# A change to a kernel

A Trainium2 kernel in raw Bass. Each change is traced through the code before it is run; then its result is given, and at the end why.

## The inputs

From the reference program:

~~~python
D_MODEL = 1024
BATCH = 1
SEQ = 256
DEPTH = 2
N_MIXERS = 3
GDN_DK = 128
GDN_DV = 128
GDN_HEADS = D_MODEL // GDN_DK
GDN_CONV = 4
GDN_CHUNK = 64
GDN_QK = GDN_HEADS * GDN_DK
GDN_V = GDN_HEADS * GDN_DV
GDN_IN = 2 * GDN_QK + 2 * GDN_V + 2 * GDN_HEADS
MOBA_DH = 128
MOBA_HEADS = D_MODEL // MOBA_DH
MOBA_BLOCK = 256
MOBA_TOPK = 3
MOBA_QBLOCK = 16
ROPE_THETA = 500000.0
ROPE_DIMS = MOBA_DH // 4
RET_DK = 256
RET_DV = 512
RET_HEADS = D_MODEL // RET_DK
RET_CHUNK = 128
XPOS_BASE = 10000.0
D_FF = ((8 * D_MODEL + 3 * 256 - 1) // (3 * 256)) * 256
DEEPNORM_ALPHA = (2 * DEPTH) ** 0.25
DEEPNORM_BETA = (8 * DEPTH) ** -0.25
LN_EPS = 1e-5
NORM_EPS = 1e-6
NEG_INF = -1e30
F32 = jnp.float32
DEPTH_2 = 1
GRID_W = 64
CTX_LEN = 256
FF_HALF = 2816
F_GROUPS = 4
F_GROUP_DIM = 128
F_WIDTH = F_GROUPS * F_GROUP_DIM
M_HEADS = 4
M_HEAD_DIM = 256
M_WIDTH = M_HEADS * M_HEAD_DIM
CONV_K = 3
CHUNK = 128
N_ADA = 9
EPS = 1e-6
COL_F = 0
COL_Q = COL_F + F_WIDTH
def setup_inputs(seed=0):
    out = dict(first_inputs(seed))
    for name, value in second_inputs(seed + 1).items():
        if name != "x":
            out[name + "_2"] = value
    return out
def setup_inputs(seed=0):
    import zlib
    import numpy as np
    out = dict(_drawn_inputs(seed))
    spreads = {}
    factors = {'a_norm_g': 21.558, 'conv_b_2': 40.029, 'head_g_2': 4.151}
    for name, (base, spread) in spreads.items():
        noise = np.random.default_rng([zlib.crc32(name.encode()), seed]).standard_normal(out[name].shape)
        drawn = base * np.exp(spread * noise) if base else spread * noise
        out[name] = jnp.asarray(drawn.astype(out[name].dtype))
    for name, factor in factors.items():
        out[name] = (out[name] * factor).astype(out[name].dtype)
    return out
~~~

## The kernel

This version passes the check below. Parts that the changes do not touch are left out, as marked.

~~~python
from contextlib import ExitStack
import numpy as np
import concourse.bass as bass
from concourse import mybir
F32 = mybir.dt.float32
F32R = mybir.dt.float32r
ALU = mybir.AluOpType
ACT = mybir.ActivationFunctionType
AX = mybir.AxisListType.X
P = 128
T = 256
TT = T // P
D = 1024
KD = D // P
# ... lines 15 to 19 left out
CC = 256
# ... lines 21 to 23 left out
M_HEADS = 4
MD = 256
# ... lines 26 to 28 left out
TAKES_OVER = {
    "gate_diag": ("diag_a", 4), "gate_row": ("diag_b", 4),
# ... lines 31 to 39 stand in the diff
    "cell": ("g_hi", 4), "kw": ("g_lo", 4), "ones_col": ("o_ps", 4), "cell_ps": ("osq", 4),
    "w_diff": ("osum", 4), "s_t": ("omean", 4), "cm_ps": ("orn", 4), "hden": ("clev", 24),
    "nq": ("norms", 2), "hneg": ("squares", 8),
# ... lines 43 to 48 left out
COL_F, COL_Q, COL_K, COL_V, COL_O, COL_GATES = 0, 512, 1536, 2560, 3584, 4608
COL_BR = COL_GATES + 4 * M_HEADS
# ... lines 51 to 57 left out
def shape_tables():
# ... lines 59 to 71 left out
    rope = np.stack([np.cos(ang), np.sin(ang)], 1).reshape(TT, P, 2, half)
# ... lines 73 to 79 stand in the diff
    table = np.zeros((P, N_TABLE), np.float32)
    for name, (at, width) in TABLES.items():
# ... lines 82 to 88 left out
    def __init__(self, name, n, kind, src, k=KD, evicted=None, own=None):
        self.name, self.n, self.kind, self.src, self.k = name, n, kind, src, k
        self.evicted, self.own = evicted, own
        self.cut, self.bank, self.last_in, self.before = [0] * n, [0] * n, [None] * n, 0
def walk(q, body, only=None):
# ... lines 94 to 98 left out
def build(nc, A, out):
# ... lines 100 to 106 left out
    ah = sb("ah", [P, KD, T], F32R)
    al = sb("al", [P, KD, T], F32R)
    x0 = sb("x0", [P, TT, D])
# ... lines 110 to 121 left out
    def at(name, kb, shape, dt=F32):
        size = int(np.prod(shape[1:])) * 4
        assert kb * 1024 + size <= ARENA * 1024, name
        return nc.alloc_sbuf_tensor_at(name, shape, dt, offset=base + int(kb * 1024))
    g_raw = at("g_raw", 51, [P, KD, 16])
    def tab(name, *dims):
        off, width = TABLES[name]
        ap = table[:, off:off + width]
        return ap.rearrange("p (a b) -> p a b", a=dims[0]) if dims else ap
    xn = at("xn", 66, [P, TT, D])
    tadd = at("tadd", 74, [P, 2, 512])
    ps = [ctx.enter_context(nc.psum_tensor(f"ps{n}", [P, 512], F32)) for n in range(8)]
    def bank(n, a):
        return ps[n][:, :].rearrange("p (a b) -> p a b", a=a)
    taken_cols = [0]
    def sm(width):
        a = small[:, taken_cols[0]:taken_cols[0] + width]
        taken_cols[0] += width
        assert taken_cols[0] <= N_SMALL
        return a
    sems = {}
    def S(name, value=None):
        old, ended = TAKES_OVER.get(name, (name, 0))
        if old not in sems:
            sems[old] = ctx.enter_context(nc.semaphore(old))
        return sems[old] if value is None else (sems[old], value + ended)
# ... lines 148 to 192 left out
    segs = {}
# ... lines 194 to 222 left out
        segs[q.name] = q
# ... lines 224 to 250 left out
    def evicted(name, j):
        q = segs[name]
        return S(q.evicted, q.before + j + 1)
# ... lines 254 to 265 left out
    def used(name, j):
        return S("used", segs[name].cut[j] + 1)
# ... lines 268 to 303 left out
    def products(pe, out_ap, pairs):
        last = None
        n = len(pairs)
        for i, (a, b) in enumerate(pairs):
            last = pe.matmul(out_ap, a, b, start=(i == 0), stop=(i == n - 1))
        return last
    def stream_pe(pe, name, xh, xl, more=lambda j: None, turn=None, only=None, ready=lambda j, tt: None):
        q = segs[name]
        def body(j, c, b):
# ... lines 313 to 357 left out
            if turn and j == 0:
# ... lines 359 to 366 left out
                last.then_inc(S("used"), 1)
                more(j)
                return
            for f in range(2):
                pairs = []
# ... lines 372 to 379 left out
                last = products(pe, ps[b][:, f * CC:f * CC + CC], pairs)
            last.then_inc(S("used"), 1)
            more(j)
        walk(q, body, only)
    ident, ones = tab("ident"), tab("ones")
# ... lines 385 to 391 stand in the diff
        [("a_conv", A["a_conv"][0].rearrange("j (r c) -> (j r) c", c=P), 96),
# ... lines 393 to 409 left out
        for name, _, n in members:
# ... lines 411 to 413 left out
    def col(name, i=0, n=1):
        g, r, _ = where[name]
        return cols[:, g, bass.ds(i + r, n)]
    def load_first(act):
        act.dma_start(table[:, 0:P], A["table"][:, 0:P]).then_inc(S("ident_in"), 16)
        for tt in range(TT):
            act.dma_start(x0[:, tt, :], A["x"][0, tt * P:tt * P + P, :]).then_inc(S(f"x_in{tt}"), 16)
    def load_params(act):
        for g, members in enumerate(groups):
            for name, src, n in members:
                r = where[name][1]
# ... lines 425 to 434 stand in the diff
        pe.wait_ge(*S("tables_in", 16))
        pe.wait_ge(*S("params_in", 16 * N_PARAM_DMA))
        for g in range(4):
            n = GROUP_ROWS[g]
            last = pe.transpose(ps[3][:, g * P:g * P + n], prow[0:n, g, :], ident[0:n, 0:n])
# ... lines 440 to 463 left out
        tt, kh = b // 2, b % 2
        return buf[:, 4 * kh:4 * kh + 4, tt * P:tt * P + P]
    def turn_act(act, n, last_of=None):
        for b in range(4):
            if n:
                act.wait_ge(*S("shifted", 4 * (n - 1) + b + 1))
                src = turn_buf(n, b)
            else:
                act.wait_ge(*S("turned", b + 1))
                src = bank(4 + b, 4)
# ... lines 474 to 477 left out
    def turn_buf(n, b):
        buf = turn4[:, b, :] if n in (1, 2, 3, 8) else xn[:, b // 2, 512 * (b % 2):512 * (b % 2) + 512] if n == 7 \
            else tadd[:, b % 2, :]
        return buf.rearrange("p (a b) -> p a b", a=4)
    def turn_dve(dve, n, scale=None):
        deep = 4 if n in (1, 2, 3, 7, 8) else 2
        def lo(b):
# ... lines 485 to 544 left out
        for tt in range(TT):
# ... lines 546 to 552 left out
        for tt in range(TT):
# ... lines 554 to 561 left out
        for tt in range(TT):
# ... lines 563 to 646 left out
    deca = at("deca", 32, [P, 2, HG, P])
# ... lines 648 to 652 left out
    erow = at("erow", 76, [P, HG, P])
# ... lines 654 to 657 left out
    wlev = x1f[:, 0:1024].rearrange("p (g a b) -> p g a b", g=2, a=HG)
    clev = x1f[:, 1024:2048].rearrange("p (g a b) -> p g a b", g=2, a=HG)
    gbf = gb[:, :, :].rearrange("p t d -> p (t d)")
    decl = gbf[:, 1024:2048].rearrange("p (n a b) -> p n a b", n=2, a=HG)
# ... lines 662 to 671 left out
    def heads(g):
        return slice(HG * g, HG * g + HG)
    def over(mask):
        return mask.unsqueeze(1).to_broadcast([P, HG, P])
    def per_head(c):
        return c.unsqueeze(2).to_broadcast([P, HG, P])
# ... lines 678 to 707 stand in the diff
                for tt in range(TT):
                    pe.matmul(ps[7][:, 128 + 16 * tt:136 + 16 * tt], tab("uf"), g_g[:, tt, :],
                              start=True, stop=True)
                    last = pe.matmul(ps[7][:, 136 + 16 * tt:144 + 16 * tt], ones, g_g[:, tt, :],
# ... lines 712 to 723 left out
    def gdn_gates_act(act):
        act.wait_ge(*S("params_in", 16 * N_PARAM_DMA))
        act.activation(g_ea, a_log, ACT.Exp).then_inc(S("exp_a"), 1)
        act.wait_ge(*S("ba", 2))
        act.activation(bexp, ba[:, :, 0:8], ACT.Exp, scale=-1.0).then_inc(S("exp_b"), 1)
        act.activation(g_exp, g_exp, ACT.Exp, scale=-1.0).then_inc(S("exp_s"), 1)
        act.wait_ge(*S("exp_b", 1))
        act.activation(lnb, bexp, ACT.Ln, bias=1.0).then_inc(S("ln_b"), 1)
        act.wait_ge(*S("exp_s", 1))
        act.activation(g_ln, g_exp, ACT.Ln, bias=1.0).then_inc(S("ln_s"), 1)
# ... lines 734 to 736 left out
        dve.tensor_scalar(negr[:, :], tab("uf"), -1.0, float(2 ** 100), ALU.add, ALU.mult)\
# ... lines 738 to 828 left out
        cum, total = g_cum[:, :, 0:8], g_cum[:, :, 8:16]
# ... lines 830 to 850 left out
        tt, g = n // 2, n % 2
# ... lines 852 to 892 left out
        tt, g = n // 2, n % 2
# ... lines 894 to 898 left out
        for sem, full, used_, buf, row in (("decl", "row_b", "low", decl, row_b),
                                           ("deca", "row_am", "att", deca, row_a)):
# ... lines 901 to 906 left out
        tt, g = n // 2, n % 2
# ... lines 908 to 928 left out
        tt, g = n // 2, n % 2
# ... lines 930 to 1105 left out
        tt, g = n // 2, n % 2
# ... lines 1107 to 1110 left out
        tt, g = n // 2, n % 2
# ... lines 1112 to 1184 left out
        for tt in range(TT):
# ... lines 1186 to 1217 left out
        for tt in range(TT):
# ... lines 1219 to 1250 left out
        for tt in range(TT):
# ... lines 1252 to 1292 left out
        for tt in range(TT):
# ... lines 1294 to 1444 left out
    MODS = [(1, 1, 0, 0), (1, 4, 3, 2), (0, 1, 0, 0), (0, 4, 3, 2), (0, 7, 6, 4)]
# ... lines 1446 to 1498 left out
        dst = ada[:, 8 * part:8 * part + 8, :].rearrange("p (i f) w -> p f i w", f=2)
        bias = col("b_ada", 8 * part, 8).rearrange("p (i f) -> p f i", f=2)
        src = ada_bank(part)[:, 256:512].rearrange("p (f i w) -> p f i w", f=2, i=4)[:, :, :, 0:2]
# ... lines 1502 to 1505 left out
        for i, (w, scale, _, g) in enumerate(MODS):
# ... lines 1507 to 1521 left out
        w, _, shift, _ = MODS[i]
# ... lines 1523 to 1525 left out
        buf = g_diag[:, :] if n < 2 else xn[:, 0, :]
# ... lines 1527 to 1570 left out
        for tt in range(TT):
# ... lines 1572 to 1581 left out
                pool.tensor_tensor(x[:, tt, :], x[:, tt, :], xn[:, tt, :], ALU.add).then_inc(S("res"), 1)
    def res_dve(dve, n, x=None):
        dve.wait_ge(*S("gate_row", 2 * n + 2))
        for tt in range(TT):
# ... lines 1586 to 1598 left out
                dve.tensor_tensor(x[:, tt, :], x[:, tt, :], xn[:, tt, :], ALU.add).then_inc(S("res"), 1)
    def rms_act(act, n, x, sem, count, step=1):
        if n == 0:
            act.wait_ge(*S("ln_done", 6))
            act.wait_ge(*S("turned", 16))
        for tt in range(TT):
            act.wait_ge(*S(sem, count + step * tt))
            act.activation(xn[:, tt, :], x[:, tt, :], ACT.Square, accum_out=rms_ss[:, tt:tt + 1])\
               .then_inc(S("rms_sq"), 1)
    def rms_pool(pool, n):
        for tt in range(TT):
            c = rms_ss[:, tt:tt + 1]
            pool.wait_ge(*S("rms_sq", 2 * n + tt + 1))
            pool.tensor_scalar(c, c, 1.0 / D, EPS, ALU.mult, ALU.add).then_inc(S("rms_mean"), 1)
            pool.wait_ge(*S("rms_mean", 2 * n + tt + 1))
            pool.tensor_tensor(c, c, half_neg[:, 0:1], ALU.pow).then_inc(S("rms_rn"), 1)
    def rms_dve(dve, n, x):
        for tt in range(TT):
            dve.wait_ge(*S("rms_rn", 2 * n + tt + 1))
            dve.tensor_scalar(xn[:, tt, :], x[:, tt, :], rms_ss[:, tt:tt + 1], None, ALU.mult)\
               .then_inc(S("rows_ready"), 1)
    def ffn_banks(tt, h):
        return ps[4 + 2 * tt + h][:, :]
    NH, W1 = M_HEADS, MD + 1
    kt = at("kt", 0, [P, KD, T])
    k_tok = at("k_tok", 8, [P, TT, D])
    v_aug = at("v_aug", 16, [P, TT, NH, W1])
    qt = at("qt", 25.125, [P, KD, T])
    hsum = at("hsum", 33.125, [P, TT, NH, MD])
    tap_x = at("tap_x", 41.125, [P, RING, 2 * T])
# ... lines 1629 to 1643 stand in the diff
    TAP_COL = {"c_k": 8, "l_k": 8, "l_q": 0}
    def conv_act(act, name, dst, more=lambda j: None):
        q, n = segs[name], CONVS[name]
        def silu(j):
            act.wait_ge(*S("taps3", 6 * (4 * n + j) + 6))
            slot = j % RING
            act.activation(dst[:, 2 * j:2 * j + 2, :].rearrange("p a t -> p (a t)"),
                           tap_y[:, slot, :], ACT.Silu).then_inc(S("conv3"), 1)
        for j in range(q.n):
            c = q.cut[j]
            slot, b = j % RING, q.bank[j]
            act.wait_ge(*S("used", c + 1))
            wait_from(act, *S("taps3", 6 * (4 * n + j - RING) + 6))
            for f in range(2):
                act.activation(tap_x[:, slot, T * f:T * f + T], ps[b][:, T * f:T * f + T],
                               ACT.Identity, bias=col("b_in", IN_COL[name] + 2 * j + f))\
                   .then_inc(S("tap_in" if f == 0 else "taken_a"), 1)
            if j:
                silu(j - 1)
            cut_ahead(act, c)
            more(j)
        silu(q.n - 1)
    def conv_dve(dve, name, more=lambda j: None):
        q, n = segs[name], CONVS[name]
        for j in range(q.n):
            c = q.cut[j]
            slot, i0 = j % RING, 6 * (4 * n + j)
            dve.wait_ge(*evicted(name, j))
            dve.wait_ge(*S("tap_in", 4 * n + j + 1))
            wait_from(dve, *S("conv3", 4 * n + j - RING + 1))
            k = TAP_COL[name] + 2 * j
            x = [tap_x[:, slot, T * f:T * f + T] for f in range(2)]
            y = [tap_y[:, slot, T * f:T * f + T] for f in range(2)]
            for f in range(2):
                dve.tensor_scalar(y[f], x[f], col("conv_w", 16 + k + f), col("conv_b", k + f),
                                  ALU.mult, ALU.add).then_inc(S("taps3"), 1)
            for f in range(2):
                dve.wait_ge(*S("taps3", i0 + f + 1))
                dve.scalar_tensor_tensor(y[f][:, 1:T], x[f][:, 0:T - 1], col("conv_w", k + f),
                                         y[f][:, 1:T], ALU.mult, ALU.add).then_inc(S("taps3"), 1)
            for f in range(2):
                dve.wait_ge(*S("taps3", i0 + f + 3))
                dve.scalar_tensor_tensor(y[f][:, 0:T - 1], x[f][:, 1:T], col("conv_w", 32 + k + f),
                                         y[f][:, 0:T - 1], ALU.mult, ALU.add).then_inc(S("taps3"), 1)
            cut_ahead(dve, c)
            more(j)
    def values_dve(dve, name, more=lambda j: None):
        q = segs[name]
        dve.wait_ge(*S("vrow_in", 16))
        for j in range(q.n):
            c = q.cut[j]
            if j % 2:
                dve.wait_ge(*S("used", c + 1))
                if name == "l_v":
                    dve.wait_ge(*S("cell_ps", 4 * j + 4))
                row = gb[:, 1, 512 * (j // 2):512 * (j // 2) + 512].rearrange("p (a b) -> p a b", a=2)
                for tt in range(TT):
                    dve.tensor_tensor(v_aug[:, tt, j - 1:j + 1, 0:MD], bank(q.bank[j - 1 + tt], 2), row,
                                      ALU.add).then_inc(S("taken_d"), 1)
# ... lines 1703 to 1821 stand in the diff
            if b == 0:
# ... lines 1823 to 1834 left out
    def update_pe(pe, u):
        h = u // 2
# ... lines 1837 to 1844 stand in the diff
            i = 2 * u + tt
            pe.wait_ge(*S("kw", i + 1))
            for kk in range(2):
                last = pe.matmul(ps[4 + 2 * (u % 2) + kk][:, 0:W1], kw[i % 2][:, kk * P:kk * P + P],
                                 v_aug[:, tt, h, :], start=(tt == 0), stop=(tt == 1))
            last.then_inc(S("cell_ps"), 1)
    def update_act(act, u):
        h, d = u // 2, u % 2
# ... lines 1853 to 1863 stand in the diff
        for kk in range(2):
            dve.tensor_copy(cell[:, d, h, kk, :], ps[4 + 2 * (u % 2) + kk][:, 0:W1]).then_inc(S("cell"), 1)
    def piece(t, i):
        return ((0, t, 6), (1, t, 7), (1 - t, 1 - t, 2))[i]
    def mask_dve(dve):
        dve.wait_ge(*S("row_am", 4))
        dve.wait_ge(*S("row_b", 4))
        dve.tensor_scalar(identr[:, :], ident, -1.0, None, ALU.mult).then_inc(S("m_mask"), 1)
    def cm_pe(pe, t):
        tile = slice(t * P, t * P + P)
        pe.wait_ge(*S("m_scan", 4))
        pe.wait_ge(*S("m_mask", 1))
        if t == 0:
            pe.wait_ge(*S("cell", 16))
            pe.wait_ge(*evicted("l_q", 3))
        for i in range(3):
            d, _, b = piece(t, i)
            wait_from(pe, *S("w_exp", 12 * (t - 1) + 4 * i + 4))
            if t and i < 2:
                pe.wait_ge(*S(("nq", "num")[i], 4))
            if i < 2:
# ... lines 1885 to 1897 stand in the diff
        for b, k in ((4, t), (5, 1 - t)):
            for h in range(NH):
                for kk in range(2):
                    last = pe.matmul(bank(b, NH)[:, h, :], kt[:, 2 * h + kk, k * P:k * P + P],
# ... lines 1902 to 1914 stand in the diff
            dve.wait_ge(*S("w_exp", 12 * t + 4 * i + 4))
            dve.scalar_tensor_tensor(s_t(t, i), bank(5 if i == 2 else 4, NH), MD ** -0.5, s_t(t, i),
                                     ALU.mult, ALU.mult).then_inc(S("s_t"), 1)
    def part_banks(h):
        return ((0, 1), (6, 7))[h % 2]
    def part_pe(pe, t, d):
# ... lines 1921 to 1927 stand in the diff
            q_bank, v_bank = part_banks(h)
            wait_from(pe, *S("nq", i - 1))
            if h == 1:
                pe.wait_ge(*S("w_exp", (8, 20, 20, 20)[2 * t + d]))
# ... lines 1932 to 1942 left out
    def part_act(act, t, d):
        for h in range(NH):
# ... lines 1945 to 1951 stand in the diff
        for h in range(NH):
            dve.wait_ge(*S("sv_ps", 4 * s + h + 1))
            dve.wait_ge(*S("nq", 4 * s + h + 1))
# ... lines 1955 to 1961 stand in the diff
        dve.reciprocal(den, den).then_inc(S("hrec"), 1)
# ... lines 1963 to 1984 left out
    def lat_in_act(act, name, j):
        dst = xft if name == "l_f" else sig_o
        c, b = segs[name].cut[j], segs[name].bank[j]
        act.wait_ge(*S("used", c + 1))
        for f in range(2):
            act.activation(dst[:, 2 * j + f, :], ps[b][:, T * f:T * f + T], ACT.Identity,
                           bias=col("b_in", (0 if name == "l_f" else 28) + 2 * j + f))\
               .then_inc(S("sig_first" if f == 0 else "taken_a"), 1)
    def gates_act(act):
# ... lines 1994 to 1996 left out
        for j in range(q.n):
            c = q.cut[j]
            act.wait_ge(*S("used", c + 1))
            for f in range(2):
                act.activation(sig_b[:, 2 * j + f, :], ps[q.bank[j]][:, T * f:T * f + T], ACT.Sigmoid,
                               bias=col("b_br", 2 * j + f))\
# ... lines 2003 to 2135 left out
    def skip_cuts(eng, name, only=None):
# ... lines 2137 to 2139 left out
    def _(sp):
        load_stream(sp)
    @block.tensor
    def _(pe):
# ... lines 2144 to 2166 left out
        ffn_pe(pe, 2, gate=0, down_turn=5)
# ... lines 2168 to 2179 stand in the diff
            if j == 3:
                k_tok_pe(pe, (2, 3))
        stream_pe(pe, "c_v", ah, al, context_rows)
# ... lines 2183 to 2185 left out
        def updates(todo):
# ... lines 2187 to 2200 stand in the diff
        part_pe(pe, 0, 0)
        stream_pe(pe, "l_o", ah, al, only=[0])
# ... lines 2203 to 2210 left out
        pe.wait_ge(*S("w_exp", 24))
# ... lines 2212 to 2218 left out
    def _(act):
# ... lines 2220 to 2249 left out
        def second_rows(e, j):
# ... lines 2251 to 2255 left out
            small_weight_load(e, 1, w_in, COL_GATES)
        ffn_act(act, 2, gate=0, up_work=second_rows, down_work=lambda e: turn_act(e, 5, "up2"))
        res_act(act, segs["down2"])
# ... lines 2259 to 2266 stand in the diff
                cut_ahead(act, c)
            if j == 1:
                m_rows_act(act, 0)
# ... lines 2270 to 2279 left out
        def keys_and_gates(j):
# ... lines 2281 to 2286 stand in the diff
            cut_ahead(act, c)
# ... lines 2288 to 2294 stand in the diff
        lat_in_act(act, "l_f", 1)
# ... lines 2296 to 2319 left out
        for tt in range(TT):
            for h in range(2):
                act.wait_ge(*S("res_half", 2 * tt + h + 1))
                half = slice(512 * h, 512 * h + 512)
                act.dma_start(out[tt * P:tt * P + P, half], x0[:, tt, half]).then_inc(S("out_done"), 16)
# ... lines 2325 to 2333 stand in the diff
        ln_rows(dve, 0)
# ... lines 2335 to 2359 left out
        def second_rows_dve(e, j):
# ... lines 2361 to 2377 stand in the diff
        turn_dve(dve, 7, mod_scale(3))
        update_dve(dve, 0)
        update_dve(dve, 1)
# ... lines 2381 to 2394 stand in the diff
        cut_ahead(dve, segs["l_o"].cut[0])
# ... lines 2396 to 2412 left out
    def _(pool):
# ... lines 2414 to 2434 left out
        res_pool(pool, 0, x1)
# ... lines 2436 to 2441 stand in the diff
        turn_pool(pool, 7, mod_shift(3))
# ... lines 2443 to 2457 left out
    A = {name: nc.dram_tensor("in_" + name, v.shape, F32, kind="ExternalInput").ap()
         for name, v in arrays.items()}
# ... lines 2460 to 2463 left out
~~~

## The check

Each version is built for the chip and then run in the instruction-level simulator with its race detector on. The run must end, and the outputs must be finite and agree with the reference within bounds. A version can fail by a data race, a semaphore race, a deadlock, NaN or inf, wrong values, a read of memory that it has not written, or a refusal by the build. The simulator fills memory that was never written with NaN and refuses most reads of bytes that still belong to an earlier tile.

## Change 1, to the kernel above

~~~diff
--- before.py
+++ after.py
@@ -31,9 +31,9 @@
     "gate_ps": ("qk_ps", 4), "res_scaled": ("vbeta", 4), "res_sq": ("kdg", 4),
     "res_a": ("kv_ps", 4), "res_rn": ("low", 4), "res": ("row_a", 2), "rms_sq": ("row_b", 4),
     "rms_mean": ("att", 4), "rms_rn": ("inv0", 4), "taps3": ("inv0_ps", 4), "conv3": ("invcopy", 4),
-    "m_gate": ("clev0", 4), "m_soft": ("w_ps", 24), "m_log": ("wlev", 24),
-    "m_exp": ("twt_ps", 24), "m_rows_ps": ("invup", 20), "m_rows": ("invtup", 24),
-    "m_first": ("row_am", 4), "m_next": ("decl", 16), "m_scan": ("deca", 16), "m_nlast": ("erow", 2),
+    "m_f": ("clev0", 4), "m_soft": ("w_ps", 24), "m_log": ("wlev", 24),
+    "m_exp": ("twt_ps", 24), "m_r": ("invup", 20), "m_cum": ("invtup", 24),
+    "m_gw": ("row_am", 4), "m_next": ("decl", 16), "m_scan": ("deca", 16), "m_nlast": ("erow", 2),
     "m_ddiff": ("qdec", 2), "m_mt": ("u_ps", 2), "m_dec": ("u", 2), "m_dd": ("s_ps", 2),
     "m_cols_ps": ("st", 2), "m_cols": ("wt_ps", 2), "m_cols0": ("wt", 2), "m_wk": ("v_ps", 2),
     "m_a": ("vnew", 2), "m_em": ("onorm", 4), "k_tok": ("ot_ps", 4), "k_tok_ps": ("gated", 4),
@@ -73,7 +73,7 @@
     t["rope"] = rope.transpose(1, 0, 2, 3).reshape(P, 64)
     sel = np.zeros((P, 4, P))
     for h in range(4):
-        sel[h, h] = 1
+        sel[h, h] = sel[32 + h, h] = 1
     t["sel"] = sel.reshape(P, 4 * P)
     th = 2 * np.pi * (i[:, None] * i[None, :] % P) / P
     t["cd"], t["nsd"] = np.cos(th) / np.sqrt(P), -np.sin(th) / np.sqrt(P)
@@ -385,7 +385,7 @@
     eps_col = sm(1)
     half_neg = sm(32)
     a_log, dt_bias = sm(8), sm(8)
-    gate_bias = sm(16)
+    gate_bias = sm(1)
     two = lambda v, n: v.rearrange("(r c) -> r c", c=P)[0:n]
     b_in = A["b_in_2"][0]
     groups = [
@@ -425,10 +425,18 @@
                 act.dma_start(prow[r:r + n, g, :], src).then_inc(S("params_in"), 16)
         act.dma_start(a_log, A["a_a_log"].broadcast_to([P, 8])).then_inc(S("params_in"), 16)
         act.dma_start(dt_bias, A["a_dt_bias"].broadcast_to([P, 8])).then_inc(S("params_in"), 16)
-        act.dma_start(gate_bias, A["b_in_2"][:, COL_GATES:COL_BR].broadcast_to([P, 16]))\
-           .then_inc(S("params_in"), 16)
+        act.wait_ge(*S("bias_zero", 2))
+        for d in range(2):
+            for c in range(2):
+                row, at_ = 64 * c + 32 * d, COL_GATES + 8 * d + 4 * c
+                act.dma_start(gate_bias[row:row + 4, :],
+                              A["b_in_2"][0, at_:at_ + 4].rearrange("(h o) -> h o", o=1))\
+                   .then_inc(S("params_in"), 16)
         act.dma_start(table[:, P:N_TABLE], A["table"][:, P:N_TABLE]).then_inc(S("tables_in"), 16)
-    N_PARAM_DMA = sum(len(m) for m in groups) + 3
+    N_PARAM_DMA = sum(len(m) for m in groups) + 6
+    def setup_dve(dve):
+        dve.memset(gate_bias[0:64, :], 0.0).then_inc(S("bias_zero"), 1)
+        dve.memset(gate_bias[64:128, :], 64.0).then_inc(S("bias_zero"), 1)
     def setup_pool(pool):
         pool.memset(half_neg, -0.5).then_inc(S("powers"), 1)
     def params_pe(pe):
@@ -678,30 +686,28 @@
     def small_weight_load(act, n, w, off):
         act.dma_start(g_raw[:, :, :], w.rearrange("(k p) n -> p k n", p=P)[:, :, off:off + 16])\
            .then_inc(S("gates_in"), 16)
-    def small_weight_cut(dve, n):
-        dve.wait_ge(*S("gates_in", 16 * (n + 1)))
+    def small_weight_cut(dve):
+        dve.wait_ge(*S("gates_in", 16))
         dve.tensor_copy(swh[:, :, :], g_raw[:, :, :]).then_inc(S("gates_cut"), 1)
-        dve.wait_ge(*S("gates_cut", 2 * n + 1))
+        dve.wait_ge(*S("gates_cut", 1))
         dve.tensor_tensor(swl[:, :, :], g_raw[:, :, :], swh[:, :, :].bitcast(F32), ALU.subtract)\
            .then_inc(S("gates_cut"), 1)
-    def gates_pe(pe, n, out_bank):
-        pe.wait_ge(*S("gates_cut", min(2 * n + 2, 4)))
-        if n == 1:
-            pe.wait_ge(*S("gate_row", 4))
+    def gates_pe(pe):
+        pe.wait_ge(*S("gates_cut", 2))
         for tt in range(TT):
             pairs = []
             c = slice(tt * P, tt * P + P)
             for k in range(KD):
                 pairs += [(ah[:, k, c], swh[:, k, :]), (ah[:, k, c], swl[:, k, :]),
                           (al[:, k, c], swh[:, k, :])]
-            last = products(pe, ps[out_bank][:, 16 * tt:16 * tt + 16], pairs)
+            last = products(pe, ps[7][:, 16 * tt:16 * tt + 16], pairs)
         last.then_inc(S("gates_ps"), 1)
     def gdn_in_pe(pe):
         pe.wait_ge(*S("act_lo", 4))
         def more(j):
             if j == 0:
                 params_pe(pe)
-                gates_pe(pe, 0, 7)
+                gates_pe(pe)
             if j == 2:
                 pe.wait_ge(*S("g", 1))
                 pe.wait_ge(*S("ba", 1))
@@ -1629,15 +1635,15 @@
     tap_y = at("tap_y", 33.125, [P, RING, 2 * T])
     kw = [at(f"kw{i}", (24.0625, 63.25)[i], [P, MD]) for i in range(2)]
     cell = at("cell", 47.125, [P, 2, NH, 2, W1])
-    m_r0, m_cm0, m_a, m_r1, m_s1, m_cm1 = (at(f"m_row{kb}_{i}", kb, [P, 2, T])
-                                           for i, kb in enumerate((74, 76, 39.125, 72, 74, 76)))
+    gwh, gwl = at("gwh", 25.125, [P, KD, P], F32R), at("gwl", 29.125, [P, KD, P], F32R)
+    m_sp, m_s, m_r, m_cm = ([at(f"m_row{n}{kb}", kb, [P, T]) for n, kb in enumerate(kbs)]
+                            for kbs in ((74, 72), (75, 73), (76, 74), (77, 76)))
+    m_a = at("m_a", 77, [P, T])
     w_buf = [at(f"w_buf{kb}", kb, [P, 512]) for kb in (8, 10, 12, 14, 72, 74)]
     m_nq = at("m_nq", 63.25, [P, NH, W1])
-    m_gate = sm(32).rearrange("p (t d c h) -> p t d c h", t=2, d=2, c=2)
-    m_sp, m_mx = (sm(16).rearrange("p (t d h) -> p t d h", t=2, d=2) for _ in range(2))
-    m_state, m_zero, m_nlast = sm(2), sm(2), sm(2)
-    m_wkc = sm(16).rearrange("p (d t h) -> p d t h", d=2, t=2)
-    m_col = sm(48).rearrange("p (d t c h) -> p d t c h", d=2, t=2, c=3)
+    m_state, m_zero, m_nlast = sm(1), sm(1), sm(1)
+    m_wkc = sm(16).rearrange("p (t d h) -> p t d h", t=2, d=2)
+    m_col = sm(48).rearrange("p (c t d h) -> p c t d h", c=3, t=2, d=2)
     m_den = sm(8).rearrange("p (s h) -> p s h", s=2)
     CONVS = {"c_k": 0, "l_k": 1, "l_q": 2}
     IN_COL = {"c_k": 12, "l_k": 12, "l_q": 4}
@@ -1703,119 +1709,114 @@
             if name == "l_v" or j < 3:
                 cut_ahead(dve, c)
             more(j)
-    def m_gates_dve(dve, n):
-        dve.wait_ge(*S("gates_ps", n + 2))
-        flat_g = m_gate.rearrange("p t d c h -> p t (d c h)")
-        dve.tensor_tensor(flat_g, ps[3][:, 0:32].rearrange("p (t c) -> p t c", t=2),
-                          gate_bias.unsqueeze(1).to_broadcast([P, 2, 16]), ALU.add)\
-           .then_inc(S("m_gate"), 1)
-        dve.wait_ge(*S("m_gate", n + 1))
-        f = m_gate[:, :, :, 1, :]
-        dve.tensor_scalar(m_mx, f, -1.0, 0.0, ALU.mult, ALU.max).then_inc(S("m_soft"), 1)
-        dve.tensor_scalar(m_sp, f, -1.0, None, ALU.mult).then_inc(S("m_soft"), 1)
-        dve.wait_ge(*S("m_soft", 4 * n + 2))
-        dve.tensor_tensor(m_sp, m_sp, f, ALU.max).then_inc(S("m_soft"), 1)
+    ROWS = slice(0, 36)
+    DIRS = (slice(0, 32), slice(32, 36))
+    def gate_weights_pool(pool):
+        pool.wait_ge(*used("down3", segs["down3"].n - 1))
+        pool.memset(gwh[:, :, :].bitcast(F32), 0.0).then_inc(S("gw_zero"), 1)
+        pool.memset(gwl[:, :, :].bitcast(F32), 0.0).then_inc(S("gw_zero"), 1)
+    def gate_weights_dve(dve):
+        dve.wait_ge(*S("gates_in", 32))
+        dve.wait_ge(*S("gw_zero", 2))
+        w = g_raw[:, :, :].rearrange("p k (d c h) -> p k d c h", d=2, c=2)
+        hi, lo = (g[:, :, :].rearrange("p k (c d r) -> p k d c r", c=2, d=2) for g in (gwh, gwl))
+        for c in range(2):
+            dve.tensor_copy(hi[:, :, :, c, 0:4], w[:, :, :, c, :]).then_inc(S("m_gw"), 1)
+        for c in range(2):
+            dve.wait_ge(*S("m_gw", c + 1))
+            dve.tensor_tensor(lo[:, :, :, c, 0:4], w[:, :, :, c, :], hi[:, :, :, c, 0:4].bitcast(F32), ALU.subtract)\
+               .then_inc(S("m_gw"), 1)
+    def m_gates_pe(pe, n):
+        pe.wait_ge(*S("m_gw", 4))
+        if n == 0:
+            pe.wait_ge(*S("gate_row", 4))
+        pairs = []
+        for k in range(KD):
+            pairs += [(gwh[:, k, 0:100], ah[:, k, :]), (gwh[:, k, 0:100], al[:, k, :]), (gwl[:, k, 0:100], ah[:, k, :])]
+        products(pe, ps[3][0:100, 0:T], pairs).then_inc(S("gates_ps"), 1)
+    def m_gates_act(act, n):
+        act.wait_ge(*S("gates_ps", n + 2))
+        act.activation(m_sp[n][ROWS, :], ps[3][64:100, 0:T], ACT.Identity, bias=gate_bias[64:100, :])\
+           .then_inc(S("m_f"), 1)
+        act.activation(m_r[n][ROWS, :], ps[3][ROWS, 0:T], ACT.Identity, bias=gate_bias[ROWS, :])\
+           .then_inc(S("m_f"), 1)
+    def m_size_dve(dve, n):
+        f, least = m_sp[n][ROWS, :], m_s[n][ROWS, :]
+        dve.wait_ge(*S("m_f", 2 * n + 2))
+        dve.tensor_scalar(least, f, 0.0, None, ALU.min).then_inc(S("m_soft"), 1)
+        dve.wait_ge(*S("m_soft", 3 * n + 1))
+        dve.scalar_tensor_tensor(f, least, -2.0, f, ALU.mult, ALU.add).then_inc(S("m_soft"), 1)
+    def m_soft_act(act, n):
+        f = m_sp[n][ROWS, :]
+        act.wait_ge(*S("m_soft", 3 * n + 2))
+        act.activation(f, f, ACT.Exp, scale=-1.0).then_inc(S("m_exp"), 1)
+        act.wait_ge(*S("m_exp", n + 1))
+        act.activation(f, f, ACT.Ln, bias=1.0).then_inc(S("m_log"), 1)
+    def along(buf, d):
+        a = buf[DIRS[d], :]
+        return a[:, ::-1] if d else a
+    def m_rows_dve(dve, n):
+        sp, cum, r, cm = m_sp[n], m_s[n], m_r[n], m_cm[n]
+        if n == 0:
+            for buf in (m_zero, m_nlast, m_state):
+                dve.memset(buf[ROWS, :], 0.0).then_inc(S("m_zeros"), 1)
         dve.wait_ge(*S("m_log", n + 1))
-        dve.tensor_tensor(m_sp, m_sp, m_mx, ALU.add).then_inc(S("m_soft"), 1)
-    def m_gates_act(act, n):
-        act.wait_ge(*S("m_soft", 4 * n + 3))
-        act.activation(m_sp, m_sp, ACT.Exp, scale=-1.0).then_inc(S("m_exp"), 1)
-        act.wait_ge(*S("m_exp", n + 1))
-        act.activation(m_sp, m_sp, ACT.Ln, bias=1.0).then_inc(S("m_log"), 1)
-    def front(d):
-        return d
-    def row(buf, d):
-        return buf[0:4, d, :]
-    def m_rows_pe(pe, n):
-        pe.wait_ge(*S("m_soft", 4 * n + 4))
-        if n == 0:
-            pe.wait_ge(*S("res_scaled", 8))
-        else:
-            pe.wait_ge(*S("cell", 16))
+        dve.tensor_tensor(sp[ROWS, :], sp[ROWS, :], cum[ROWS, :], ALU.subtract).then_inc(S("m_soft"), 1)
+        dve.wait_ge(*S("m_soft", 3 * n + 3))
+        dve.wait_ge(*S("m_zeros", 3))
         for d in range(2):
-            u = tab("uf" if d == 0 else "ub")
-            for tt in range(TT):
-                o = ps[4][0:4, T * d + P * tt:T * d + P * tt + P]
-                pe.matmul(o, m_gate[:, tt, d, 0, :], ident, start=(d == tt == 0), stop=False)
-                if tt != front(d):
-                    pe.matmul(o, m_sp[:, front(d), d, :], ones, start=False, stop=False)
-                pe.matmul(o, m_sp[:, tt, d, :], u, start=False, stop=(d == tt == 1))
+            dve.tensor_tensor_scan(along(cum, d), along(sp, d), along(sp, d), m_zero[DIRS[d], :], ALU.add, ALU.max)\
+               .then_inc(S("m_cum"), 1)
+        dve.wait_ge(*S("m_cum", 2 * n + 2))
+        dve.tensor_tensor(r[ROWS, :], r[ROWS, :], cum[ROWS, :], ALU.add).then_inc(S("m_r"), 1)
+        dve.wait_ge(*S("m_r", n + 1))
+        if n:
+            dve.wait_ge(*S("m_next", 2))
         for d in range(2):
-            u = tab("uf" if d == 0 else "ub")
-            for tt in range(TT):
-                if n == 0:
-                    last = pe.matmul(ps[5][0:4, d:d + 1], m_sp[:, tt, d, :], ones[:, 0:1],
-                                     start=(tt == 0), stop=(tt == 1))
-                else:
-                    o = ps[5][0:4, T * d + P * tt:T * d + P * tt + P]
-                    if tt != front(d):
-                        pe.matmul(o, m_sp[:, front(d), d, :], ones, start=(d == tt == 0), stop=False)
-                    last = pe.matmul(o, m_sp[:, tt, d, :], u, start=(d == tt == 0), stop=(d == tt == 1))
-        last.then_inc(S("m_rows_ps"), 1)
-    def m_rows_dve(dve, n):
-        r, cm, init = ((m_r0, m_cm0, m_zero), (m_r1, m_cm1, m_state))[n]
-        dve.wait_ge(*S("m_rows_ps", n + 1))
-        dve.tensor_copy(r[0:4, :, :].rearrange("p d t -> p (d t)"), ps[4][0:4, :]).then_inc(S("m_rows"), 1)
-        if n == 0:
-            dve.memset(m_zero[0:4, :], 0.0).then_inc(S("m_first"), 1)
-            dve.wait_ge(*S("m_first", 1))
-        else:
-            dve.tensor_copy(m_s1[0:4, :, :].rearrange("p d t -> p (d t)"), ps[5][0:4, :])\
-               .then_inc(S("m_rows"), 1)
-            dve.wait_ge(*S("m_next", 2))
-        dve.wait_ge(*S("m_rows", 1 if n == 0 else 3))
-        for d in range(2):
-            a, b = row(r, d), row(cm, d)
-            if d:
-                a, b = a[:, ::-1], b[:, ::-1]
-            dve.tensor_tensor_scan(b, a, a, init[0:4, d:d + 1], ALU.max, ALU.max).then_inc(S("m_scan"), 1)
+            init = (m_zero, m_state)[n]
+            dve.tensor_tensor_scan(along(cm, d), along(r, d), along(r, d), init[DIRS[d], :], ALU.max, ALU.max)\
+               .then_inc(S("m_scan"), 1)
         dve.wait_ge(*S("m_scan", 2 * n + 2))
         if n == 0:
             for d in range(2):
-                last = cm[0:4, d, (T - 1, 0)[d]:(T, 1)[d]]
-                dve.tensor_scalar(m_nlast[0:4, d:d + 1], last, -1.0, None, ALU.mult).then_inc(S("m_nlast"), 1)
-                dve.tensor_tensor(m_state[0:4, d:d + 1], last, ps[5][0:4, d:d + 1], ALU.subtract)\
-                   .then_inc(S("m_next"), 1)
+                p, t = slice(32 * d, 32 * d + 4), slice((T - 1, 0)[d], (T, 1)[d])
+                dve.tensor_scalar(m_nlast[p, :], cm[p, t], -1.0, None, ALU.mult).then_inc(S("m_nlast"), 1)
+                dve.tensor_tensor(m_state[p, :], cm[p, t], cum[p, t], ALU.subtract).then_inc(S("m_next"), 1)
         else:
-            dve.tensor_tensor(m_s1[0:4, :, :], m_cm1[0:4, :, :], m_s1[0:4, :, :], ALU.subtract)\
-               .then_inc(S("m_mt"), 1)
+            dve.tensor_tensor(cum[ROWS, :], cm[ROWS, :], cum[ROWS, :], ALU.subtract).then_inc(S("m_mt"), 1)
     def m_rows_act(act, n):
         if n == 0:
             act.wait_ge(*S("m_nlast", 2))
-            for d in range(2):
-                act.activation(row(m_r0, d), row(m_r0, d), ACT.Exp, bias=m_nlast[0:4, d:d + 1])\
-                   .then_inc(S("m_wk"), 1)
+            act.activation(m_r[0][ROWS, :], m_r[0][ROWS, :], ACT.Exp, bias=m_nlast[ROWS, :]).then_inc(S("m_wk"), 1)
             return
         act.wait_ge(*S("m_scan", 4))
-        for d in range(2):
-            act.activation(row(m_a, d), row(m_cm1, d), ACT.Exp, scale=-1.0, bias=m_state[0:4, d:d + 1])\
-               .then_inc(S("m_a"), 1)
+        act.activation(m_a[ROWS, :], m_cm[1][ROWS, :], ACT.Exp, scale=-1.0, bias=m_state[ROWS, :])\
+           .then_inc(S("m_a"), 1)
         act.wait_ge(*S("m_mt", 1))
-        act.activation(m_s1[0:4, :, :], m_s1[0:4, :, :], ACT.Exp, scale=-1.0).then_inc(S("m_em"), 1)
+        act.activation(m_s[1][ROWS, :], m_s[1][ROWS, :], ACT.Exp, scale=-1.0).then_inc(S("m_em"), 1)
     def m_cols_pe(pe, n):
         if n == 0:
-            pe.wait_ge(*S("m_wk", 2))
-            out_, kinds = ps[4], [m_r0]
+            pe.wait_ge(*S("m_wk", 1))
+            pe.wait_ge(*S("res_scaled", 8))
+            kinds = [m_r[0]]
         else:
-            pe.wait_ge(*S("m_a", 2))
+            pe.wait_ge(*S("m_a", 1))
             pe.wait_ge(*S("m_em", 1))
-            pe.wait_ge(*evicted("l_q", 3))
-            out_, kinds = ps[1], [m_r1, m_a, m_s1]
-        for d in range(2):
+            pe.wait_ge(*S("cell", 16))
+            kinds = [m_r[1], m_a, m_s[1]]
+        for c, buf in enumerate(kinds):
             for tt in range(TT):
-                for c, buf in enumerate(kinds):
-                    at_ = ((d * 2 + tt) * len(kinds) + c) * 4
-                    last = pe.matmul(out_[:, at_:at_ + 4], buf[0:4, d, tt * P:tt * P + P], ident[0:4, 0:4],
-                                     start=True, stop=True)
+                at_ = 36 * (TT * c + tt)
+                last = pe.matmul(ps[4][:, at_:at_ + 36], buf[ROWS, tt * P:tt * P + P], ident[ROWS, 0:36],
+                                 start=True, stop=True)
         last.then_inc(S("m_cols_ps"), 1)
     def m_cols_dve(dve, n):
         dve.wait_ge(*S("m_cols_ps", n + 1))
-        if n == 0:
-            dve.tensor_copy(m_wkc, ps[4][:, 0:16].rearrange("p (d t h) -> p d t h", d=2, t=2))\
-               .then_inc(S("m_cols"), 1)
-        else:
-            dve.tensor_copy(m_col, ps[1][:, 0:48].rearrange("p (d t c h) -> p d t c h", d=2, t=2, c=3))\
-               .then_inc(S("m_cols"), 1)
+        for c in range((1, 3)[n]):
+            dst = m_wkc if n == 0 else m_col[:, c, :, :, :]
+            for d in range(2):
+                src = ps[4][:, 72 * c:72 * c + 72].rearrange("p (t r) -> p t r", t=TT)[:, :, 32 * d:32 * d + 4]
+                dve.tensor_copy(dst[:, :, d, :], src).then_inc(S("m_cols"), 1)
     def k_tok_pe(pe, blocks):
         for b in blocks:
             tt, kh = b // 2, b % 2
@@ -1837,8 +1838,7 @@
         if u == 0:
             pe.wait_ge(*evicted("c_v", 3))
             pe.wait_ge(*S("ones_col", 1))
-            pe.wait_ge(*S("m_cols", 1))
-            pe.wait_ge(*S("m_next", 2))
+            pe.wait_ge(*S("m_cols", 2))
             pe.wait_ge(*S("k_tok", 4))
         wait_from(pe, *S("cell", 2 * (u - 1)))
         for tt in range(TT):
@@ -1853,11 +1853,11 @@
         for tt in range(TT):
             i = 2 * u + tt
             if i == 0:
-                act.wait_ge(*S("m_cols", 1))
+                act.wait_ge(*S("m_cols", 2))
                 act.wait_ge(*S("k_tok", 4))
             wait_from(act, *S("cell_ps", i - 1))
             act.activation(kw[i % 2][:, :], k_tok[:, tt, h * MD:h * MD + MD], ACT.Copy,
-                           scale=m_wkc[:, d, tt, h:h + 1]).then_inc(S("kw"), 1)
+                           scale=m_wkc[:, tt, d, h:h + 1]).then_inc(S("kw"), 1)
     def update_dve(dve, u):
         h, d = u // 2, u % 2
         dve.wait_ge(*S("cell_ps", 2 * u + 2))
@@ -1885,13 +1885,13 @@
                 left, right = ((identr, negr), (negr, identr))[d]
                 pe.matmul(bank(b, NH), left[:, :], over(right[:, :]), start=True, stop=False)
             for h in range(NH):
-                last = pe.matmul(bank(b, NH)[:, h, :], tab("sel", 4)[0:4, h, :], m_cm1[0:4, d, tile],
+                last = pe.matmul(bank(b, NH)[:, h, :], tab("sel", 4)[32 * d:32 * d + 4, h, :], m_cm[1][32 * d:32 * d + 4, tile],
                                  start=(i == 2 and h == 0), stop=(h == NH - 1))
             last.then_inc(S("cm_ps"), 1)
     def st_pe(pe, t):
         if t == 0:
             pe.wait_ge(*S("conv3", 12))
-            pe.wait_ge(*S("m_rows", 3))
+            pe.wait_ge(*S("m_cols", 8))
             pe.wait_ge(*S("cell", 16))
         else:
             pe.wait_ge(*S("s_t", 3))
@@ -1902,13 +1902,13 @@
                                      qt[:, 2 * h + kk, t * P:t * P + P], start=(kk == 0), stop=(kk == 1))
         last.then_inc(S("st_ps"), 1)
     def weights_act(act, t):
-        act.wait_ge(*S("m_cols", 2))
+        act.wait_ge(*S("m_cols", 8))
         for i in range(3):
             d, k, b = piece(t, i)
             act.wait_ge(*S("cm_ps", 3 * t + i + 1))
             for h in range(NH):
                 act.activation(s_t(t, i)[:, h, :], bank(b, NH)[:, h, :], ACT.Exp, scale=-1.0,
-                               bias=m_col[:, d, k, 0, h:h + 1]).then_inc(S("w_exp"), 1)
+                               bias=m_col[:, 0, k, d, h:h + 1]).then_inc(S("w_exp"), 1)
     def weights_dve(dve, t):
         dve.wait_ge(*S("st_ps", t + 1))
         for i in range(3):
@@ -1921,7 +1921,7 @@
         tile = slice(t * P, t * P + P)
         other = d == 1 - t
         pe.wait_ge(*S("cell", 16))
-        pe.wait_ge(*S("m_cols", 2))
+        pe.wait_ge(*S("m_cols", 8))
         pe.wait_ge(*evicted("l_v", 3))
         for h in range(NH):
             i = 4 * (2 * t + d) + h
@@ -1945,7 +1945,7 @@
             i = 4 * (2 * t + d) + h
             act.wait_ge(*S("qc_ps", i + 1))
             wait_from(act, *S("hout", i - 3))
-            act.activation(m_nq[:, h, :], ps[part_banks(h)[0]][:, 0:W1], ACT.Copy, scale=m_col[:, d, t, 1, h:h + 1])\
+            act.activation(m_nq[:, h, :], ps[part_banks(h)[0]][:, 0:W1], ACT.Copy, scale=m_col[:, 1, t, d, h:h + 1])\
                .then_inc(S("nq"), 1)
     def part_dve(dve, t, d):
         s = 2 * t + d
@@ -1955,7 +1955,7 @@
             dve.tensor_tensor(m_nq[:, h, :], m_nq[:, h, :], ps[part_banks(h)[1]][:, 0:W1], ALU.add).then_inc(S("num"), 1)
         den, n = m_den[:, s % 2, :], m_nq[:, :, MD]
         dve.wait_ge(*S("num", 4 * s + 4))
-        dve.scalar_tensor_tensor(den, n, -1.0, m_col[:, d, t, 2, :], ALU.mult, ALU.max).then_inc(S("hneg"), 1)
+        dve.scalar_tensor_tensor(den, n, -1.0, m_col[:, 2, t, d, :], ALU.mult, ALU.max).then_inc(S("hneg"), 1)
         dve.wait_ge(*S("hneg", s + 1))
         dve.tensor_tensor(den, den, n, ALU.max).then_inc(S("hden"), 1)
         dve.wait_ge(*S("hden", s + 1))
@@ -2168,12 +2168,9 @@
         pe.wait_ge(*S("act_lo", 24))
         ffn_pe(pe, 3, gate=1, down_turn=6)
         pe.wait_ge(*S("act_lo", 28))
-        gates_pe(pe, 1, 3)
-        stream_pe(pe, "c_k", ah, al)
-        pe.wait_ge(*S("m_gate", 1))
+        stream_pe(pe, "c_k", ah, al, lambda j: m_gates_pe(pe, 0) if j == 1 else None)
+        pe.wait_ge(*S("m_f", 2))
         def context_rows(j):
-            if j == 0:
-                m_rows_pe(pe, 0)
             if j == 2:
                 m_cols_pe(pe, 0)
                 k_tok_pe(pe, (0, 1))
@@ -2187,14 +2184,13 @@
             return lambda j: update_pe(pe, todo[j]) if j in todo else None
         def keys_and_gates(j):
             if j == 1:
-                gates_pe(pe, 2, 3)
+                m_gates_pe(pe, 1)
             updates({0: 2, 1: 3, 3: 4})(j)
         stream_pe(pe, "l_k", ah, al, keys_and_gates, turn=7)
-        pe.wait_ge(*S("m_gate", 2))
+        pe.wait_ge(*S("m_f", 4))
         stream_pe(pe, "l_v", ah, al, updates({0: 5, 1: 6, 2: 7}))
-        stream_pe(pe, "l_q", ah, al, lambda j: m_rows_pe(pe, 1) if j == 0 else None)
+        stream_pe(pe, "l_q", ah, al, lambda j: m_cols_pe(pe, 1) if j == 1 else None)
         stream_pe(pe, "l_f", ah, al, only=[0])
-        m_cols_pe(pe, 1)
         st_pe(pe, 0)
         cm_pe(pe, 0)
         stream_pe(pe, "l_f", ah, al, only=[1])
@@ -2259,8 +2255,13 @@
         ffn_act(act, 3, gate=1, up_work=lambda e, j: rms_act(e, 2, x1, "res", 1) if j == UP_AT else None,
                 down_work=lambda e: turn_act(e, 6, "up3"))
         res_act(act, segs["down3"])
-        m_gates_act(act, 0)
-        conv_act(act, "c_k", kt, lambda j: rms_act(act, 3, x0, "res", 3) if j == 2 else None)
+        def context_gates(j):
+            if j == 1:
+                m_gates_act(act, 0)
+            if j == 2:
+                m_soft_act(act, 0)
+                rms_act(act, 3, x0, "res", 3)
+        conv_act(act, "c_k", kt, context_gates)
         q = segs["c_v"]
         def context_rows(j, c, b):
             if j < 3:
@@ -2281,6 +2282,8 @@
             if j == 1:
                 m_gates_act(act, 1)
             else:
+                if j == 2:
+                    m_soft_act(act, 1)
                 update_act(act, {0: 3, 2: 4, 3: 5}[j])
         conv_act(act, "l_k", kt, keys_and_gates)
         def value_cuts(j, c, b):
@@ -2288,7 +2291,7 @@
             if j < 2:
                 update_act(act, 6 + j)
         walk(segs["l_v"], value_cuts)
-        conv_act(act, "l_q", qt, lambda j: m_rows_act(act, 1) if j == 2 else None)
+        conv_act(act, "l_q", qt, lambda j: m_rows_act(act, 1) if j == 0 else None)
         lat_in_act(act, "l_f", 0)
         cut_ahead(act, segs["l_f"].cut[0])
         weights_act(act, 0)
@@ -2325,9 +2328,10 @@
         act.wait_ge(*S("out_done", 64))
     @block.vector
     def _(dve):
+        setup_dve(dve)
         turn_dve(dve, 0)
         start_cuts(dve)
-        small_weight_cut(dve, 0)
+        small_weight_cut(dve)
         gdn_in_dve(dve)
         gdn_dve(dve)
         ln_sums_of_out(dve, 0, segs["g_out"])
@@ -2361,17 +2365,21 @@
             if j != UP_AT:
                 return
             rms_dve(e, 1, x0)
-            small_weight_cut(e, 1)
         ffn_dve(dve, 2, up_work=second_rows_dve, down_work=lambda e: turn_dve(e, 5, mod_scale(2)))
         res_dve(dve, 0)
         ffn_dve(dve, 3, up_work=lambda e, j: rms_dve(e, 2, x1) if j == UP_AT else None, down_work=lambda e: turn_dve(e, 6, mod_scale(1)))
-        m_gates_dve(dve, 0)
+        gate_weights_dve(dve)
         mask_dve(dve)
         res_dve(dve, 1)
-        conv_dve(dve, "c_k", lambda j: rms_dve(dve, 3, x0) if j == 2 else None)
+        def context_gates_dve(j):
+            if j == 1:
+                m_size_dve(dve, 0)
+            if j == 2:
+                rms_dve(dve, 3, x0)
+            if j == 3:
+                m_rows_dve(dve, 0)
+        conv_dve(dve, "c_k", context_gates_dve)
         def context_rows_dve(j):
-            if j == 0:
-                m_rows_dve(dve, 0)
             if j == 2:
                 m_cols_dve(dve, 0)
         values_dve(dve, "c_v", context_rows_dve)
@@ -2381,14 +2389,15 @@
         cut_ahead(dve, segs["c_v"].cut[3])
         def cells_and_gates(j):
             if j == 1:
-                m_gates_dve(dve, 1)
+                m_size_dve(dve, 1)
             if j:
                 update_dve(dve, j + 1)
+            if j == 3:
+                m_rows_dve(dve, 1)
         conv_dve(dve, "l_k", cells_and_gates)
         values_dve(dve, "l_v", lambda j: update_dve(dve, 5 + j) if j < 3 else None)
-        conv_dve(dve, "l_q", lambda j: m_rows_dve(dve, 1) if j == 1 else None)
+        conv_dve(dve, "l_q", lambda j: m_cols_dve(dve, 1) if j == 2 else None)
         cut_ahead(dve, segs["l_f"].cut[0])
-        m_cols_dve(dve, 1)
         weights_dve(dve, 0)
         part_dve(dve, 0, 0)
         cut_ahead(dve, segs["l_f"].cut[1])
@@ -2436,6 +2445,7 @@
         gate_rows_pool(pool, 1)
         rms_pool(pool, 2)
         turn_pool(pool, 6, mod_shift(1))
+        gate_weights_pool(pool)
         res_pool(pool, 1, x0)
         rms_pool(pool, 3)
         ones_pool(pool)
~~~

### Trace

1. Hunks in order.
- TAKES_OVER: `m_f`, `m_r`, `m_cum`, `m_gw` replace `m_gate`, `m_rows_ps`, `m_rows`, `m_first` with the same old semaphores and bases.
- Table `sel`: second copy at rows 32..35.
- `gate_bias` becomes one column; two DVE memsets, four DMAs, `bias_zero`, N_PARAM_DMA +6.
- `small_weight_cut` and `gates_pe` lose their index.
- Arena: `gwh` 25.125, `gwl` 29.125; row buffers at 72..78; small columns reshaped.
- Gate path rewritten: pool zeroing (`gw_zero`), DVE weight split, PE into `ps[3][0:100]`, ACT, DVE scans, `m_zeros`, column transposes through `ps[4]`.
- `update_*`, `st_pe`, `weights_act`, `part_*`: new `m_cols` counts and `m_col` order; `cm_pe`: `sel` and `m_cm` operands at partitions `32 * d`.
- Engine programs: the calls move among c_k, c_v, l_k, l_q.

2. Setup. DVE memsets rows 0:64 to 0.0 and 64:128 to 64.0, two increments. SP waits `bias_zero` 2 before the DMAs. Rows written are 0:4, 32:36, 64:68, 96:100, from columns COL_GATES + 8d + 4c, matching the w layout (d c h). The count was two broadcasts plus one; it is now two plus four, so +6. `setup_dve` is first on DVE and waits for nothing, so no cycle forms.

3. Weights. Each of `gwh`, `gwl` has 8*128*4 = 4096 bytes: 25.125..29.125 and 29.125..33.125. `kw[0]` ends at 25.0625 and `tap_y` begins at 33.125. `qt` covers both. Its first write is silu(0) of l_q on ACT, after ACT has waited `gates_ps` 3, which completes the last PE read. Before: the pool waits `used("down3", last)`, so the down products are over. Apart from `deca` at 32, what else lived in 25..33 stands in omitted lines.

4. Split. Column 64c+32d+r: `hi[:, :, :, c, 0:4]` is [P,8,2,4], and so is `w[:, :, :, c, :]`; three free dimensions each. `m_gw` goes 1, 2 for the copies, and subtract c waits c+1, in order on DVE. PE waits 4. The pool zeros are waited for with `gw_zero` 2, so columns 4..31 and their like are written zeros. Does `g_raw` at 51 survive until after down3? It used to be read during ffn 2; now it must hold through ffn 3. `cell`, 47.125..63.1875, covers it but is written much later on the same DVE. Ffn buffers are in omitted lines; nothing printed writes there.

5. Semaphore question: `m_gw` shares `row_am`, and `mask_dve` then waits `row_am` 4 after values 5..8. The first four belong to the GDN phase, long ordered before. `row_b` shows the same form: `rms_sq` has already raised it before that wait, and the value only grows. A wait for 4 is met by the old increments, before any `m_gw`. No ambiguity found.

6. Deadlock around down3. DVE in `gate_weights_dve` waits for pool; pool waits for PE's last down3 product; the DVE cuts for it precede in `ffn_dve(3)`. The earlier code waited here for `gates_ps` 2, which lay behind down3 too. It closes.

7. Gates on PE: `gwh[:, k, 0:100]` gives M=100, N=256, one bank, start on the first of 24 products. Bank 3 for n=0: `gate_row` 4 is waited; the reader is ACT, and PE waits `m_f` 2 before c_v. For n=1, l_k's first block has waited for turn 7 (`act_lo`) earlier on PE, and `m_f` 4 guards l_v.

8. ACT reads `ps[3][64:100]` with bias rows 64:100 into rows 0:36, starts at 64 and 0, 36 partitions: the quadrant starts fit. f on spare rows is 0+64. `m_size_dve`: least=min(f,0), f-2*least=|f|. ACT gives ln(1+exp(-|f|)); subtracting least is softplus(-f). Spare rows give 0. Counts of `m_soft`: 1,2,3 then 4,5,6, waits 3n+1..3n+3 agree.

9. Scans. State = max(sp+state, sp) with state >= 0, a running sum; d=1 runs reversed over rows 32:36. The old PE sums added the other half to tt=0 for d=1, the same quantity. r=i+cum, then max scan from zero or `m_state`. `m_state`=cm_last-cum_last equals the old subtraction of the total. `m_zeros` 3 guards the three memsets. Every DVE operand here starts at partition 0 or at 32 alike, so no mixed-quadrant pair appears.

10. Row buffers. `m_sp[0]`..`m_cm[0]` sit on `tadd` 74..78: turn 6 was its user, and PE waited `act_lo` 28 before the gates. `m_sp[1]`, `m_s[1]` at 72, 73 lie in xn; turn 7 is over once l_k's first block is multiplied, and `gates_ps` 3 follows. `m_r[1]` at 74 replaces `m_sp[0]`: ACT has waited `m_cols` 2, behind the scans. `m_cm[1]` at 76 replaces `m_r[0]`: DVE waited `m_cols_ps` 1. `m_a` at 77 replaces `m_cm[0]`: ACT waits `m_scan` 4, behind DVE's `m_next`. `w_buf` 72 and 74 are written after `m_cols` 8.

11. Columns. K=36, out 36 wide at 36*(2c+tt), last end 216, in bank 4. All 36 rows of each buffer are written, so no unwritten bytes enter the product. Could 0*inf arise? r-cm_last <= 0, and cm-cum >= i, so the exponentials stay finite. DVE takes 0:4 and 32:36; increments 2 then 6, total 8; waits 2 and 8 agree. `m_cols_pe(1)` waits `cell` 16, and `st_pe` rewrites bank 4 only after `m_cols` 8. Whether `k_tok_pe` touches bank 4 after `m_cols_pe(0)` is omitted.

12. Order of the second set. PE l_q j=1 waits `m_a`, `m_em` from ACT at j=0, which waits `m_scan` 4 and `m_mt` from DVE at l_k j=3; DVE reads columns at l_q j=2. First set: PE c_k j=1, ACT j=1, DVE size j=1, ACT soft j=2, DVE rows j=3. In ACT, silu(1) before more(2) needs DVE taps of j=1, issued before DVE's `m_f` wait. No cycle.

13. `cm_pe` for d=1 uses `sel` and `m_cm[1]` at partitions 32:36, a row tile at 32. The Trainium skill warns that two row tiles of one tiling mode must not write one bank together. Here all four K=4 products of a bank share one row tile, following a full K=128 product; pieces use banks 6, 7, 2. For d=1 `sel[32+h, h]` is one, so the value is right. How such a mix of tile heights behaves beyond program order the skill does not say.

14. Three new semaphores (`bias_zero`, `gw_zero`, `m_zeros`) take over nothing; the total cannot be formed. Removed names: every printed wait on `m_gate`, `m_rows`, `m_rows_ps`, `m_first` is gone.

15. Weighing. No printed line gives a fault. The riskiest new access is the early zeroing of 25..33, closed by `used("down3", ...)`, with the longer life of `g_raw` next. Residual risk is in omitted lines and bank 4 neighbours. A pass is forecast; a data race would be the likeliest alternative.

Verdict before the run: it passes the check (chance of passing: 72 in 100).

### Result

The version passed the check. It also gave the right result on a Trainium2 chip.

## Why change 1 passed

A near version failed with a data race:

~~~text
PsumBankConflict: PSUM bank conflict (core 0): DVE READ(ps3) and the earlier PE WRITE(ps3) both use PSUM bank 3, partitions 0-31, and nothing orders them: the earlier instruction is PE instruction #7872 and engine DVE is only synchronized with PE instructions through #7800.
Prior Instruction I-9667 :  PE Matmult out=[dt.float32@ps3_set:[[512, 128], [1, 512]]] in=[dt.float32r@whi_set+1536:[[6144, 128], [1, 512]], dt.float32r@al_set+896:[[2048, 128], [1, 128]]] start_tensor_calc=False stop_tensor_calc=False tile_size=(128, 128) tile_position=(0, 0)  update:S[used]++1
[cut]
~~~

From that version to this one:

~~~diff
--- before.py
+++ after.py
@@ -1731,6 +1731,4 @@
         if n == 0:
             pe.wait_ge(*S("gate_row", 4))
-        else:
-            pe.wait_ge(*S("m_r", 1))
         pairs = []
         for k in range(KD):
@@ -1741,7 +1739,9 @@
         act.activation(m_sp[n][ROWS, :], ps[3][64:100, 0:T], ACT.Identity, bias=gate_bias[64:100, :])\
            .then_inc(S("m_f"), 1)
+        act.activation(m_r[n][ROWS, :], ps[3][ROWS, 0:T], ACT.Identity, bias=gate_bias[ROWS, :])\
+           .then_inc(S("m_f"), 1)
     def m_size_dve(dve, n):
         f, least = m_sp[n][ROWS, :], m_s[n][ROWS, :]
-        dve.wait_ge(*S("m_f", n + 1))
+        dve.wait_ge(*S("m_f", 2 * n + 2))
         dve.tensor_scalar(least, f, 0.0, None, ALU.min).then_inc(S("m_soft"), 1)
         dve.wait_ge(*S("m_soft", 3 * n + 1))
@@ -1769,6 +1769,5 @@
                .then_inc(S("m_cum"), 1)
         dve.wait_ge(*S("m_cum", 2 * n + 2))
-        dve.scalar_tensor_tensor(r[ROWS, :], ps[3][ROWS, 0:T], gate_bias[ROWS, :], cum[ROWS, :], ALU.add, ALU.add)\
-           .then_inc(S("m_r"), 1)
+        dve.tensor_tensor(r[ROWS, :], r[ROWS, :], cum[ROWS, :], ALU.add).then_inc(S("m_r"), 1)
         dve.wait_ge(*S("m_r", n + 1))
         if n:
@@ -2171,4 +2170,5 @@
         pe.wait_ge(*S("act_lo", 28))
         stream_pe(pe, "c_k", ah, al, lambda j: m_gates_pe(pe, 0) if j == 1 else None)
+        pe.wait_ge(*S("m_f", 2))
         def context_rows(j):
             if j == 2:
@@ -2188,7 +2188,7 @@
             updates({0: 2, 1: 3, 3: 4})(j)
         stream_pe(pe, "l_k", ah, al, keys_and_gates, turn=7)
+        pe.wait_ge(*S("m_f", 4))
         stream_pe(pe, "l_v", ah, al, updates({0: 5, 1: 6, 2: 7}))
         stream_pe(pe, "l_q", ah, al, lambda j: m_cols_pe(pe, 1) if j == 1 else None)
-        pe.wait_ge(*S("m_r", 2))
         stream_pe(pe, "l_f", ah, al, only=[0])
         st_pe(pe, 0)
~~~

The place most easily broken is bank 3. `products(pe, ps[3][0:100, 0:T], pairs)` fills it inside c_k and again inside l_k, and a later stream reuses it.

In this version both readers are on ACT. `m_gates_act` copies `ps[3][64:100, 0:T]` and `ps[3][ROWS, 0:T]` to SBUF, raising `m_f` twice. PE waits `m_f` 2 before c_v and `m_f` 4 before l_v, so later writes follow both copies. DVE then adds `cum` to the SBUF row `r`.

The near version left the rows 0:36 in PSUM for a DVE `scalar_tensor_tensor` in `m_rows_dve`, issued only at j == 3. PE's waits on that read were `m_r` 1, before the second gate product, and `m_r` 2, before l_f. The first came only after c_v and the second only after l_v, so nothing held c_v behind the first DVE read or l_v behind the second.

The message shows that gap: PE write #7872 into ps3, a 512-column product with `al` as one operand, against a DVE read synchronised only through #7800. That is likely a value stream's product; c_v or l_v is not pinned.

The deciding rule, in the message and in the Trainium skill's PSUM page, is that two engines on one bank and quadrant need an order. The near version on a chip is not run.

The trace in hindsight. The forecast was right. Step 7 decided it: it names the `m_f` 2 wait before c_v and `m_f` 4 before l_v, which keep PE off bank 3 until ACT has read it.

Step 13 is false in "following a full K=128 product" for every bank: that product stands under `if i < 2:`, so banks 6 and 7 have it and bank 2 starts with the first K=4 product.

Step 15 ranked the zeroing of 25..33 as riskiest, not bank 3. Steps 3, 4, 11 and 14 rested partly on left-out lines: earlier users of that space, the life of `g_raw`, bank 4 in `k_tok_pe`, the semaphore total. The pass settles these for the simulator, and the separate chip run gave the right result with the row tile at 32.

To carry over. When small results stay in a PSUM bank that a later stream reuses, list every engine that reads them and check that the writing engine waits for the last of those reads before the stream's first write to that bank.
